# A change to a kernel

A Trainium2 kernel in Tile for eight cores. Each change is traced through the code before it is run; then its result is given, and at the end why.

## The inputs

From the reference program:

~~~python
D_MODEL = 1024
BATCH = 1
SEQ = 1024
DEPTH = 1
D_CONV = D_MODEL // 2
D_POOL = D_MODEL // 2
D_SC = D_MODEL // 2
CONV_A_K = 31
SC_K = 3
POOL_WINDOWS = (2, 4, 8, 16)
N_POOL_GROUPS = len(POOL_WINDOWS)
POOL_GROUP_DIM = D_POOL // N_POOL_GROUPS
POOL_OUT_DIM = D_MODEL // N_POOL_GROUPS
MAX_WINDOW = max(POOL_WINDOWS)
N_BRANCH = 3
PROJ_SPLITS = (D_CONV, 2 * D_CONV, 2 * D_CONV + D_POOL, 2 * D_CONV + D_POOL + D_SC,
               2 * D_CONV + D_POOL + 2 * D_SC, 2 * D_CONV + D_POOL + 3 * D_SC)
D_IN_PROJ = 2 * D_CONV + D_POOL + 3 * D_SC + N_BRANCH * D_MODEL
N_MEM = 256
XATTN_HEADS = 4
XATTN_HEAD_DIM = D_MODEL // XATTN_HEADS
MOE_GROUPS = 4
EXPERTS_PER_GROUP = 4
N_EXPERTS = MOE_GROUPS * EXPERTS_PER_GROUP
EXPERT_TOP_K = 2
D_EXPERT = D_MODEL // 4
EPS = 1e-6
kernel_name = "hybrid_gated_conv_pool_shortconv_hiermoe"
~~~

The reference program's inputs, by name, type and shape, before any split over the cores:

~~~text
x: bfloat16 [1, 1024, 1024]
mem: bfloat16 [1, 256, 1024]
norm_mix_g: bfloat16 [1, 1024]
w_in: bfloat16 [1, 1024, 6144]
conv_a_w: bfloat16 [1, 31, 512]
conv_a_b: bfloat16 [1, 512]
ln_a_g: bfloat16 [1, 512]
ln_a_b: bfloat16 [1, 512]
w_a_out: bfloat16 [1, 512, 1024]
w_pool_grp: bfloat16 [1, 4, 128, 256]
pool_scale: bfloat16 [1, 1024]
conv_c_w: bfloat16 [1, 3, 512]
w_c_out: bfloat16 [1, 512, 1024]
w_o: bfloat16 [1, 1024, 1024]
norm_x_g: bfloat16 [1, 1024]
norm_mem_g: bfloat16 [1, 1024]
w_xq: bfloat16 [1, 1024, 1024]
w_xkv: bfloat16 [1, 1024, 2048]
w_xo: bfloat16 [1, 1024, 1024]
norm_ffn_g: bfloat16 [1, 1024]
w_rg: bfloat16 [1, 1024, 4]
b_rg: bfloat16 [1, 4]
w_re: bfloat16 [1, 1024, 16]
b_re: bfloat16 [1, 16]
w_e_gate: bfloat16 [1, 16, 1024, 256]
w_e_up: bfloat16 [1, 16, 1024, 256]
w_e_down: bfloat16 [1, 16, 256, 1024]
norm_f_g: bfloat16 [1024]
~~~

## The kernel

This version passes the check below.

~~~python
from contextlib import ExitStack
from concourse import mybir, bass
AF = mybir.ActivationFunctionType
OP = mybir.AluOpType
AX = mybir.AxisListType
F32 = mybir.dt.float32
F16 = mybir.dt.float16
BF = mybir.dt.bfloat16
GROUPS = [list(range(8))]
P = 128
HALO = 32
NT = P + HALO
CAP = 48
EPS = 1e-6
QORD = (0, 2, 1, 3)
WARM0 = 9
WARM1 = 6
WARM2 = 8
WARM3 = 4
def input_shard_spec():
    return {}
def kernel(tc, ins, outs):
    nc = tc.nc
    pid = nc.sync.partition_id()
    pid_v = nc.vector.partition_id()
    V, S, G, T = nc.vector, nc.scalar, nc.gpsimd, nc.tensor
    x = ins["x"][0]
    w_in = ins["w_in"][0]
    with ExitStack() as stack:
        per = stack.enter_context(tc.sbuf_pool(name="per", bufs=1))
        wst = stack.enter_context(tc.sbuf_pool(name="wst", bufs=7))
        tmp = stack.enter_context(tc.sbuf_pool(name="tmp", bufs=2))
        pp = stack.enter_context(tc.psum_pool(name="ps", bufs=6))
        pt = stack.enter_context(tc.psum_pool(name="pt", bufs=2))
        ET = mybir.EngineType
        order = ExitStack()
        order.enter_context(tc.manual_schedule(engines={ET.PE, ET.DVE, ET.Activation, ET.Pool}))
        collectives = ExitStack()
        phase = ExitStack()
        cur_pool = [phase.enter_context(tc.sbuf_pool(name="early", bufs=1))]
        def tile(shape, dt, name, tag=None):
            return cur_pool[0].tile(shape, dt, name=name, tag=tag or name)
        def keep(shape, dt, name):
            return per.tile(shape, dt, name=name, tag=name)
        def hl(shape, name):
            return tmp.tile(shape, F16, name=name, tag="hl", bufs=6)
        def big(shape, name, dt=F32):
            return tmp.tile(shape, dt, name=name, tag="b4", bufs=5)
        def psum(shape, dt=F32):
            return pp.tile(shape, dt, name="mm", tag="mm")
        def psum_t(shape, dt=F32):
            return pt.tile(shape, dt, name="tr", tag="tr")
        def stream(shape):
            return wst.tile(shape, BF, name="wchunk", tag="wchunk")
        def load_half(t, w, c0, o0):
            nc.sync.dma_start(out=t[:, :, o0:o0 + 256], in_=w[:, c0:c0 + 256].rearrange("(k p) c -> p k c", p=P))
        def load_chunk(w, c0):
            t = stream([P, 8, 512])
            nc.sync.dma_start(out=t[:], in_=w[:, c0:c0 + 512].rearrange("(k p) c -> p k c", p=P))
            return t
        def bc(ap, n, axis):
            sh = list(ap.shape)
            sh.insert(axis, n)
            return ap.unsqueeze(axis).to_broadcast(sh)
        x_tok = tile([P, 1024], BF, "x_tok")
        nc.sync.dma_start(out=x_tok[:], in_=x[bass.ds(pid * P, P), :])
        x_hal = tile([HALO, 1024], BF, "x_hal")
        nc.sync.dma_start(out=x_hal[:], in_=x[bass.ds(((pid + 7) % 8) * P + (P - HALO), HALO), :])
        vec_at = {}
        def load_vecs(t, names, eng):
            row = 0
            for name, n in names:
                src = ins[name]
                if name == "conv_c_w":
                    src = src[0].rearrange("k (a b) -> (k a) b", b=P)
                else:
                    src = src.rearrange("o (a b) -> (o a) b", b=P)
                eng.dma_start(out=t[row:row + n, :], in_=src)
                vec_at[name] = (t, row)
                row += n
        vec_1 = keep([24, P], BF, "vec_1")
        load_vecs(vec_1, (("norm_mix_g", 8), ("conv_a_b", 4), ("conv_c_w", 12)), nc.scalar)
        vec_b = keep([124, P], BF, "vec_b")
        nc.scalar.dma_start(out=vec_b[:], in_=ins["conv_a_w"][0].rearrange("k (a b) -> (k a) b", b=P))
        wv = stream([P, 8, 512])
        wg = stream([P, 8, 512])
        for o0 in (0, 256):
            load_half(wv, w_in, o0, o0)
            load_half(wg, w_in, 512 + o0, o0)
        wu = load_chunk(w_in, 1024)
        wcx = load_chunk(w_in, 1536)
        wcc_w = load_chunk(w_in, 2560)
        mem_t = tile([P, 2, 1024], BF, "mem_t")
        nc.sync.dma_start(out=mem_t[:], in_=ins["mem"][0].rearrange("(a p) d -> p a d", p=P))
        wkv = tile([P, 8, 2, P], BF, "wkv")
        for j in range(2):
            nc.sync.dma_start(
                out=wkv[:, :, j, :],
                in_=ins["w_xkv"][0][:, bass.ds(pid * P + j * 1024, P)].rearrange("(k p) c -> p k c", p=P))
        wcb = load_chunk(w_in, 2048)
        dum = keep([P, 512], BF, "dum")
        V.memset(dum[:], 0.0)
        act0 = keep([P, 1], F32, "act0")
        S.activation(act0[:], dum[:, 0:1], AF.Tanh)
        def warm(n):
            ps = psum_t([P, 512])
            for _ in range(n):
                T.matmul(ps[:], dum[:, 0:P], dum[:], start=True, stop=True)
        idf = keep([P, P], F32, "idf")
        V.memset(idf[:], 1.0)
        G.affine_select(out=idf[:], in_=idf[:], pattern=[[-1, P]], compare_op=OP.is_equal, fill=0.0, base=0,
                        channel_multiplier=1)
        jp1 = keep([P, 16], F32, "jp1")
        G.iota(jp1[:], pattern=[[1, 16]], base=1, channel_multiplier=0, allow_small_or_imprecise_dtypes=True)
        vec_2 = keep([40, P], BF, "vec_2")
        load_vecs(vec_2, (("norm_mem_g", 8), ("pool_scale", 8), ("ln_a_g", 4), ("ln_a_b", 4), ("norm_x_g", 8),
                          ("norm_ffn_g", 8)), nc.gpsimd)
        kv = tile([P, 8, 1024], F16, "kv")
        ccx = collectives.enter_context(tc.collective(replica_groups=GROUPS, shared_outs=[kv[:]], sems=1))
        rsx = keep([P, 2], F32, "rsx")
        V.memset(rsx[:], 1.0)
        nhalf = keep([P, 2], F32, "nhalf")
        V.memset(nhalf[:], -0.5)
        ones = keep([P, P], F32, "ones")
        V.memset(ones[:], 1.0)
        mtab = keep([P, 8], F32, "mtab")
        V.memset(mtab[:], 1.0)
        V.memset(mtab[:, 0:1], 0.0)
        idb = keep([P, P], BF, "idb")
        V.tensor_copy(idb[:], idf[:])
        idh = keep([P, P], F16, "idh")
        V.tensor_copy(idh[:], idf[:])
        mask = keep([P, 1], F32, "mask")
        warm(WARM0)
        def pow_mhalf(ap):
            G.tensor_tensor(ap, ap, nhalf[:ap.shape[0], 0:ap.shape[1]], OP.pow)
        vcols = {}
        def vec_cols(t, n):
            ps = psum_t([P, n], BF)
            T.transpose(ps[:], t[:], idb[:n, :n])
            v = keep([P, n], F32, f"vcol{n}")
            V.tensor_copy(v[:], ps[:])
            vcols[id(t)] = v
        def cols(name, i, n):
            t, r = vec_at[name]
            return vcols[id(t)][:, r + i:r + i + n]
        vec_cols(vec_1, 24)
        h_hi = tile([P, 8, NT], F16, "h_hi")
        h_lo = tile([P, 8, NT], F16, "h_lo")
        sq = big([P, 1024], "sq")
        S.activation(sq[:], x_tok[:], AF.Square, accum_out=rsx[:, 0:1])
        sqh = big([P, 1024], "sqh")
        V.scalar_tensor_tensor(sqh[:HALO], x_hal[:], 1.0, x_hal[:], OP.mult, OP.mult, accum_out=rsx[:HALO, 1:2])
        V.tensor_scalar(rsx[:], rsx[:], 1.0 / 1024, EPS, OP.mult, OP.add)
        pow_mhalf(rsx[:])
        xT = keep([P, 8, P], BF, "xT")
        xps = []
        for hf in range(2):
            ps = psum([P, 4, NT], BF)
            for k in range(4):
                c = (hf * 4 + k) * P
                T.transpose(ps[:, k, HALO:NT], x_tok[:, c:c + P], idb[:])
                T.transpose(ps[:, k, 0:HALO], x_hal[:, c:c + P], idb[:HALO, :HALO])
            xps.append(ps)
        h1s = []
        def times_g(q):
            h1 = big([P, 2, NT], "h1")
            V.tensor_tensor(h1[:], xps[q // 2][:, (q % 2) * 2:(q % 2) * 2 + 2], bc(cols("norm_mix_g", q * 2, 2), NT, 2),
                            OP.mult)
            h1s.append(h1)
        V.tensor_copy(mask[:], mtab[:, bass.ds(pid_v, 1)])
        times_g(0)
        V.tensor_tensor(rsx[:, 1:2], rsx[:, 1:2], mask[:], OP.mult)
        dgx = keep([P, NT], F32, "dgx")
        V.tensor_scalar(dgx[:, HALO:], idf[:], rsx[:, 0:1], None, OP.mult)
        V.tensor_scalar(dgx[:HALO, 0:HALO], idf[:HALO, :HALO], rsx[:HALO, 1:2], None, OP.mult)
        times_g(1)
        times_g(2)
        psr = psum_t([P, NT])
        T.matmul(psr[:, HALO:], ones[:], dgx[:, HALO:], start=True, stop=True)
        T.matmul(psr[:, 0:HALO], ones[:HALO, :], dgx[:HALO, 0:HALO], start=True, stop=True)
        rb = keep([P, NT], F32, "rb")
        S.copy(rb[:], psr[:])
        for q in range(4):
            sl = slice(q * 2, q * 2 + 2)
            h1 = h1s[q]
            V.tensor_tensor(h1[:], h1[:], bc(rb[:], 2, 1), OP.mult)
            if q == 0:
                times_g(3)
            S.copy(h_hi[:, sl, :], h1[:])
            V.tensor_tensor(h_lo[:, sl, :], h1[:], h_hi[:, sl, :], OP.subtract)
        for hf in range(2):
            S.copy(xT[:, hf * 4:hf * 4 + 4, :], xps[hf][:, :, HALO:])
        def proj(out, w, c0, lo=0):
            for k in range(8):
                T.matmul(out, w[:, k, c0:c0 + P], h_hi[:, k, lo:], start=(k == 0), stop=False)
                T.matmul(out, w[:, k, c0:c0 + P], h_lo[:, k, lo:], start=False, stop=(k == 7))
        def proj_multi(pss, o, w, cs, first, lo):
            for k in range(8):
                for src in (h_hi, h_lo):
                    for ps, c in zip(pss, cs):
                        T.matmul(ps[:, o, lo:], w[:, k, c * P:c * P + P], src[:, k, lo:],
                                 start=(first and k == 0 and src is h_hi), stop=(k == 7 and src is h_lo),
                                 skip_group_check=True)
        wconv = keep([P, 124], F32, "wconv")
        imask = keep([P, 1], F32, "imask")
        V.tensor_scalar(imask[:], mask[:], -1.0, 1.0, OP.mult, OP.add)
        invc = keep([P, 4, 16], F32, "invc")
        for g, w in enumerate((2, 4, 8, 16)):
            V.tensor_scalar(invc[:, g, :], jp1[:], float(w), None, OP.min)
        V.reciprocal(invc[:], invc[:])
        for g, w in enumerate((2, 4, 8, 16)):
            V.tensor_scalar(invc[:, g, :], invc[:, g, :], -1.0 / w, imask[:], OP.add, OP.mult)
        for g, w in enumerate((2, 4, 8, 16)):
            V.tensor_scalar(invc[:, g, :], invc[:, g, :], 1.0 / w, None, OP.add)
        a_sb = tile([P, 4, NT], F32, "a_sb")
        acv = tile([P, 4, P], F32, "acv")
        def tap(c, k):
            w = wconv[:, k * 4 + c:k * 4 + c + 1]
            src = a_sb[:, c, HALO - 30 + k:HALO - 30 + k + P]
            if c < 2:
                if k == 0:
                    V.tensor_scalar(acv[:, c, :], src, w, cols("conv_a_b", c, 1), OP.mult, OP.add)
                else:
                    V.scalar_tensor_tensor(acv[:, c, :], src, w, acv[:, c, :], OP.mult, OP.add)
            elif k == 0:
                S.activation(acv[:, c, :], src, AF.Identity, scale=w, bias=cols("conv_a_b", c, 1))
            else:
                pr = tmp.tile([P, P], F32, name="cpr", tag="cpr", bufs=6)
                S.activation(pr[:], src, AF.Copy, scale=w)
                G.tensor_tensor(acv[:, c, :], acv[:, c, :], pr[:], OP.add)
        taps_v = [(c, k) for k in range(31) for c in (0, 1)]
        taps_p = [(c, k) for k in range(31) for c in (2, 3)]
        def fill(nv, np_):
            for taps, n in ((taps_p, np_), (taps_v, nv)):
                for c, k in taps[:n]:
                    tap(c, k)
                del taps[:n]
        for cp in ((0, 1), (2, 3)):
            pss = [psum([P, 2, NT]) for _ in cp]
            proj_multi(pss, 0, wv, cp, True, 2)
            proj_multi(pss, 1, wg, cp, False, 2)
            if cp[0] == 0:
                ps = psum_t([P, 124], BF)
                T.transpose(ps[:], vec_b[:], idb[:124, :124])
                V.tensor_scalar(wconv[:], ps[:], 0.5, None, OP.mult)
            else:
                fill(16, 0)
            for c, ps in zip(cp, pss):
                tg = tmp.tile([P, NT], F32, name="tg", tag="tg")
                S.activation(tg[:, 2:], ps[:, 1, 2:], AF.Tanh, scale=0.5)
                V.scalar_tensor_tensor(a_sb[:, c, 2:], tg[:, 2:], 1.0, ps[:, 0, 2:], OP.add, OP.mult)
        u = tile([P, 4, NT], F32, "u")
        PL = HALO - 16
        for g in range(0, 4, 2):
            ps = psum([P, 2, NT])
            proj(ps[:, 0, PL:], wu, g * P, PL)
            proj(ps[:, 1, PL:], wu, (g + 1) * P, PL)
            fill(8, 5)
            S.copy(u[:, g:g + 2, PL:], ps[:, :, PL:])
        vec_cols(vec_2, 40)
        rm = keep([P, 2], F32, "rm")
        for a in range(2):
            sqm = big([P, 1024], "sqm")
            S.activation(sqm[:], mem_t[:, a, :], AF.Square, accum_out=rm[:, a:a + 1])
        wcc = keep([P, 12], F32, "wcc")
        V.tensor_scalar(wcc[:], cols("conv_c_w", 0, 12), 2.0, None, OP.mult)
        cc = tile([P, 4, NT], F32, "cc")
        CL = HALO - 2
        lev = []
        for c in range(4):
            ps = psum([P, 2, NT])
            proj(ps[:, 0, CL:], wcx, c * P, CL)
            proj(ps[:, 1, CL:], wcc_w, c * P, CL)
            step = 1 << c
            cur = lev[-1] if lev else u
            nxt = tile([P, 4 - c, NT], F32, f"lev{c}")
            st = PL + 2 * step - 1
            off = 1 if lev else 0
            G.tensor_tensor(nxt[:, :, st:NT], cur[:, off:, st:NT], cur[:, off:, st - step:NT - step], OP.add)
            lev.append(nxt)
            if c == 0:
                V.tensor_scalar(rm[:], rm[:], 1.0 / 1024, EPS, OP.mult, OP.add)
                pow_mhalf(rm[:])
            fill(5, 3)
            if c == 1:
                dgm = keep([P, 2, P], F32, "dgm")
                for a in range(2):
                    V.tensor_scalar(dgm[:, a, :], idf[:], rm[:, a:a + 1], None, OP.mult)
            cx = tmp.tile([P, NT], F32, name="cx", tag="cx")
            S.copy(cx[:, CL:], ps[:, 0, CL:])
            V.tensor_tensor(cc[:, c, CL:], cx[:, CL:], ps[:, 1, CL:], OP.mult)
        m_hi = tile([P, 8, 256], F16, "m_hi")
        m_lo = tile([P, 8, 256], F16, "m_lo")
        psb = psum([P, 4, P])
        m1s = []
        def mem_lo(q4):
            sl = slice(q4 * 2, q4 * 2 + 2)
            V.tensor_tensor(m_lo[:, sl, :], m1s[q4][:], m_hi[:, sl, :], OP.subtract)
        for q4 in range(4):
            ps = psum([P, 2, 256], BF)
            for k in range(2):
                for a in range(2):
                    c = (q4 * 2 + k) * P
                    T.transpose(ps[:, k, a * P:(a + 1) * P], mem_t[:, a, c:c + P], idb[:])
            m1 = big([P, 2, 256], "m1")
            V.tensor_tensor(m1[:], ps[:], bc(cols("norm_mem_g", q4 * 2, 2), 256, 2), OP.mult)
            m1s.append(m1)
            if q4:
                mem_lo(q4 - 1)
            S.copy(m_hi[:, q4 * 2:q4 * 2 + 2, :], m1[:])
            fill(0, 3)
            proj(psb[:, q4, :], wcb, q4 * P, HALO)
        mem_lo(3)
        psr = psum_t([P, 256])
        for a in range(2):
            T.matmul(psr[:, a * P:(a + 1) * P], ones[:], dgm[:, a, :], start=True, stop=True)
        rbm = keep([P, 256], F32, "rbm")
        S.copy(rbm[:], psr[:])
        kv_my = tile([P, 1024], F16, "kv_my")
        ps = psum([P, 256])
        for k in range(8):
            T.matmul(ps[:], wkv[:, k, 0, :], m_hi[:, k, :], start=(k == 0), stop=False)
            T.matmul(ps[:], wkv[:, k, 0, :], m_lo[:, k, :], start=False, stop=(k == 7))
        fill(3, 4)
        kf = tile([P, 256], F32, "kf")
        V.tensor_tensor(kf[:], ps[:], rbm[:], OP.mult)
        S.copy(kv_my[:, 0:256], kf[:])
        V.tensor_tensor(kv_my[:, 256:512], kf[:], kv_my[:, 0:256], OP.subtract)
        ps = psum([P, 2, P])
        for a in range(2):
            for k in range(8):
                T.matmul(ps[:, a, :], m_hi[:, k, a * P:(a + 1) * P], wkv[:, k, 1, :], start=(k == 0), stop=False)
                T.matmul(ps[:, a, :], m_lo[:, k, a * P:(a + 1) * P], wkv[:, k, 1, :], start=False, stop=(k == 7))
        fill(4, 3)
        for a in range(2):
            S.activation(kv_my[:, 512 + a * P:512 + (a + 1) * P], ps[:, a, :], AF.Copy, scale=rm[:, a:a + 1])
            V.scalar_tensor_tensor(kv_my[:, 768 + a * P:768 + (a + 1) * P], ps[:, a, :], rm[:, a:a + 1],
                                   kv_my[:, 512 + a * P:512 + (a + 1) * P], OP.mult, OP.subtract)
        inc = ccx.remote_dma_broadcast_einops(kv[:], kv_my[:], remote_sem=ccx.sems[0], repeat="R p c -> S p R c")
        ccx.wait_inc(ccx.sems[0], inc, acquire=[kv[:]])
        collectives.close()
        gt = tile([P, 24, P], F32, "gt")
        ps2 = keep([P, 8], F32, "ps2")
        V.tensor_scalar(ps2[:], cols("pool_scale", 0, 8), 2.0, None, OP.mult)
        lnh = keep([P, 8], F32, "lnh")
        V.tensor_scalar(lnh[:], cols("ln_a_g", 0, 8), 0.5, None, OP.mult)
        def gate_tile(ps, wch, j):
            proj(ps[:, j, :], wch, j * P, HALO)
        def gate_evac(i, ps):
            sl = slice(i * 4, i * 4 + 4)
            S.activation(gt[:, sl, :], ps[:], AF.Tanh, scale=0.5)
            if i in (2, 3):
                b = bc(ps2[:, i * 4 - 8:i * 4 - 4], P, 2)
                V.scalar_tensor_tensor(gt[:, sl, :], gt[:, sl, :], 1.0, b, OP.add, OP.mult)
        def short_conv():
            ccv = tile([P, 4, P], F32, "ccv")
            for c in range(4):
                for k in range(3):
                    w = wcc[:, k * 4 + c:k * 4 + c + 1]
                    src = cc[:, c, CL + k:CL + k + P]
                    if k == 0:
                        V.tensor_scalar(ccv[:, c, :], src, w, None, OP.mult)
                    else:
                        V.scalar_tensor_tensor(ccv[:, c, :], src, w, ccv[:, c, :], OP.mult, OP.add)
            V.tensor_tensor(ccv[:], ccv[:], psb[:], OP.mult)
            c_hi = tile([P, 4, P], F16, "c_hi")
            c_lo = tile([P, 4, P], F16, "c_lo")
            S.copy(c_hi[:], ccv[:])
            V.tensor_tensor(c_lo[:], ccv[:], c_hi[:], OP.subtract)
            return c_hi, c_lo
        def pool_diff():
            pm = tile([P, 4, P], F32, "pm")
            for g, w in enumerate((2, 4, 8, 16)):
                V.scalar_tensor_tensor(pm[:, g, 16:], lev[g][:, 0, HALO + 16:], 1.0 / w, u[:, g, HALO + 16:],
                                       OP.mult, OP.subtract)
                V.tensor_tensor(pm[:, g, 0:16], lev[g][:, 0, HALO:HALO + 16], invc[:, g, :], OP.mult)
            V.tensor_tensor(pm[:, :, 0:16], pm[:, :, 0:16], u[:, :, HALO:HALO + 16], OP.subtract)
            p_hi = tile([P, 4, P], F16, "p_hi")
            p_lo = tile([P, 4, P], F16, "p_lo")
            S.copy(p_hi[:], pm[:])
            V.tensor_tensor(p_lo[:], pm[:], p_hi[:], OP.subtract)
            return p_hi, p_lo
        for i in (2, 3, 4, 5):
            wch = load_chunk(w_in, 3072 + i * 512)
            ps = psum([P, 4, P])
            for j in range(4):
                gate_tile(ps, wch, j)
            if i == 2:
                fill(5, 6)
            elif i == 3:
                p_hi, p_lo = pool_diff()
                fill(0, 6)
            elif i == 4:
                c_hi, c_lo = short_conv()
                fill(62, 62)
            gate_evac(i, ps)
        wp = keep([P, 4, 256], BF, "wp")
        nc.sync.dma_start(out=wp[:], in_=ins["w_pool_grp"][0].rearrange("g p c -> p g c"))
        wc = stream([P, 4, 1024])
        nc.sync.dma_start(out=wc[:], in_=ins["w_c_out"][0].rearrange("(k p) c -> p k c", p=P))
        wg0 = load_chunk(w_in, 3072)
        wg1 = load_chunk(w_in, 3072 + 512)
        wa = stream([P, 4, 1024])
        nc.sync.dma_start(out=wa[:], in_=ins["w_a_out"][0].rearrange("(k p) c -> p k c", p=P))
        mg = keep([P, 8, P], F32, "mg")
        mt = big([P, 8, P], "mt")
        for hf in range(2):
            ps = psum([P, 4, P])
            for j in range(4):
                d = hf * 4 + j
                g = d // 2
                T.matmul(ps[:, j, :], wp[:, g, (d % 2) * P:(d % 2 + 1) * P], p_hi[:, g, :], start=True, stop=False)
                T.matmul(ps[:, j, :], wp[:, g, (d % 2) * P:(d % 2 + 1) * P], p_lo[:, g, :], start=False, stop=True)
            V.tensor_tensor(mg[:, hf * 4:hf * 4 + 4, :], gt[:, 8 + hf * 4:12 + hf * 4, :], ps[:], OP.mult)
        def mm_tiles(pss, wsel, hi, lo, ks, tiles, first, last):
            for d in tiles:
                for src in (hi, lo):
                    for k in ks:
                        T.matmul(pss[d // 4][:, d % 4, :], wsel(d, k), src[:, k, :],
                                 start=(first and d % 4 == 0 and src is hi and k == ks[0]),
                                 stop=(last and src is lo and k == ks[-1]), skip_group_check=True)
        def branch_mms(wb, hi, lo, evac):
            pss = [psum([P, 4, P]) for _ in range(2)]
            for q in QORD:
                mm_tiles(pss, lambda d, k: wb[:, k, d * P:(d + 1) * P], hi, lo, range(4), (2 * q, 2 * q + 1), True, True)
                evac(q, slice(2 * q, 2 * q + 2), pss[q // 2][:, (q % 2) * 2:(q % 2) * 2 + 2, :])
        def add_branch(g0):
            def evac(q, sl, ps):
                V.scalar_tensor_tensor(mt[:, sl, :], gt[:, g0 + 2 * q:g0 + 2 * q + 2, :], 1.0, ps, OP.add, OP.mult)
                V.tensor_tensor(mg[:, sl, :], mg[:, sl, :], mt[:, sl, :], OP.add)
            return evac
        branch_mms(wc, c_hi, c_lo, add_branch(16))
        asq = big([P, 4, P], "asq")
        S.activation(asq[:], acv[:], AF.Square)
        ps = psum_t([P, 2])
        for c in range(4):
            T.matmul(ps[:, 0:1], acv[:, c, :], ones[:, 0:1], start=(c == 0), stop=(c == 3))
        for c in range(4):
            T.matmul(ps[:, 1:2], asq[:, c, :], ones[:, 0:1], start=(c == 0), stop=(c == 3))
        mv = keep([P, 2], F32, "mv")
        V.tensor_scalar(mv[:], ps[:], 1.0 / 512, None, OP.mult)
        lr = keep([P, 2], F32, "lr")
        V.tensor_tensor(lr[:, 0:1], mv[:, 0:1], mv[:, 0:1], OP.mult)
        V.tensor_tensor(lr[:, 0:1], mv[:, 1:2], lr[:, 0:1], OP.subtract)
        V.tensor_scalar(lr[:, 0:1], lr[:, 0:1], 0.0, EPS, OP.max, OP.add)
        pow_mhalf(lr[:, 0:1])
        V.tensor_tensor(lr[:, 1:2], lr[:, 0:1], mv[:, 0:1], OP.mult)
        dga = keep([P, 2, P], F32, "dga")
        for i in range(2):
            V.tensor_scalar(dga[:, i, :], idf[:], lr[:, i:i + 1], None, OP.mult)
        psg = psum([P, 4, P])
        for j in range(3):
            gate_tile(psg, wg0, j)
        ps = psum_t([P, 2, P])
        for i in range(2):
            T.matmul(ps[:, i, :], ones[:], dga[:, i, :], start=True, stop=True)
        gate_tile(psg, wg0, 3)
        gate_evac(0, psg)
        V.tensor_tensor(acv[:], acv[:], bc(ps[:, 0, :], 4, 1), OP.mult)
        V.tensor_tensor(acv[:], acv[:], bc(ps[:, 1, :], 4, 1), OP.subtract)
        ath = big([P, 4, P], "ath")
        for c in range(4):
            S.activation(ath[:, c, :], acv[:, c, :], AF.Tanh, scale=lnh[:, c:c + 1], bias=lnh[:, 4 + c:5 + c])
            V.tensor_scalar(acv[:, c, :], acv[:, c, :], cols("ln_a_g", c, 1), cols("ln_a_b", c, 1), OP.mult, OP.add)
        V.scalar_tensor_tensor(acv[:], ath[:], 1.0, acv[:], OP.add, OP.mult)
        a_hi = tile([P, 4, P], F16, "a_hi")
        a_lo = tile([P, 4, P], F16, "a_lo")
        S.copy(a_hi[:], acv[:])
        V.tensor_tensor(a_lo[:], acv[:], a_hi[:], OP.subtract)
        psg = psum([P, 4, P])
        for j in range(4):
            gate_tile(psg, wg1, j)
        gate_evac(1, psg)
        order.close()
        order.enter_context(tc.manual_schedule(engines={ET.PE}))
        def load2(w):
            return [load_chunk(w, 0), load_chunk(w, 512)]
        wo = load2(ins["w_o"][0])
        wq = load2(ins["w_xq"][0])
        wxo = load2(ins["w_xo"][0])
        wr = keep([P, 8, 20], BF, "wr")
        nc.sync.dma_start(out=wr[:, :, 0:4], in_=ins["w_rg"][0].rearrange("(k p) c -> p k c", p=P))
        nc.sync.dma_start(out=wr[:, :, 4:20], in_=ins["w_re"][0].rearrange("(k p) c -> p k c", p=P))
        br_t = keep([P, 20], BF, "br_t")
        nc.sync.dma_start(out=br_t[:, 0:4], in_=ins["b_rg"][0:1, :].to_broadcast([P, 4]))
        nc.sync.dma_start(out=br_t[:, 4:20], in_=ins["b_re"][0:1, :].to_broadcast([P, 16]))
        weg = stream([P, 2, 8, 256])
        weu = stream([P, 2, 8, 256])
        wed = stream([P, 2, 2, 1024])
        for j in range(2):
            for t, n in ((weg, "w_e_gate"), (weu, "w_e_up"), (wed, "w_e_down")):
                nc.sync.dma_start(out=t[:, j], in_=ins[n][0][bass.ds(pid + 8 * j, 1)].rearrange("o (k p) c -> p (o k) c", p=P))
        gf = keep([P, 1024], BF, "gf")
        nc.sync.dma_start(out=gf[:], in_=ins["norm_f_g"][:].unsqueeze(0).to_broadcast([P, 1024]))
        mg_hi, mg_lo = hl([P, 8, P], "mg_hi"), hl([P, 8, P], "mg_lo")
        def last_branch(q, sl, ps):
            add_branch(0)(q, sl, ps)
            S.copy(mg_hi[:, sl, :], mg[:, sl, :])
            V.tensor_tensor(mg_lo[:, sl, :], mg[:, sl, :], mg_hi[:, sl, :], OP.subtract)
        branch_mms(wa, a_hi, a_lo, last_branch)
        def mm1024(w2, hi, lo, evac, mid=None, parts=None):
            pss = [psum([P, 4, P]) for _ in range(2)]
            wsel = lambda d, k: w2[d // 4][:, k, (d % 4) * P:(d % 4 + 1) * P]
            mm_tiles(pss, wsel, hi, lo, (0, 1), range(8), True, False)
            if parts:
                parts()
            mm_tiles(pss, wsel, hi, lo, (4, 5), range(8), False, False)
            if mid:
                mid()
            for q in QORD:
                mm_tiles(pss, wsel, hi, lo, (2, 3, 6, 7), (2 * q, 2 * q + 1), False, True)
                evac(q, slice(2 * q, 2 * q + 2), pss[q // 2][:, (q % 2) * 2:(q % 2) * 2 + 2, :])
        def rms_col(sq, name, post):
            ps = psum_t([P, 1])
            for k in range(8):
                T.matmul(ps[:], sq[:, k, :], ones[:, 0:1], start=(k == 0), stop=(k == 7))
            r = keep([P, 1], F32, name)
            V.tensor_scalar(r[:], ps[:], 1.0 / 1024, EPS, OP.mult, OP.add)
            pow_mhalf(r[:])
            post(r)
        x1T = keep([P, 8, P], F32, "x1T")
        hx_hi, hx_lo = hl([P, 8, P], "hx_hi"), hl([P, 8, P], "hx_lo")
        sq1 = big([P, 8, P], "sq1")
        xg1 = big([P, 8, P], "xg1")
        def evac_x1(q, sl, ps):
            V.scalar_tensor_tensor(x1T[:, sl, :], ps, 0.25, xT[:, sl, :], OP.mult, OP.add)
            V.tensor_tensor(xg1[:, sl, :], x1T[:, sl, :], bc(cols("norm_x_g", q * 2, 2), P, 2), OP.mult)
            S.copy(hx_hi[:, sl, :], xg1[:, sl, :])
            V.tensor_tensor(hx_lo[:, sl, :], xg1[:, sl, :], hx_hi[:, sl, :], OP.subtract)
            S.activation(sq1[:, sl, :], x1T[:, sl, :], AF.Square)
        mm1024(wo, mg_hi, mg_lo, evac_x1)
        q_hi = hl([P, 8, P], "q_hi")
        q_lo = hl([P, 8, P], "q_lo")
        r1 = keep([P, 1], F32, "r1s")
        nr1 = keep([P, 1], F32, "nr1")
        def r1_post(r):
            V.tensor_scalar(r1[:], r[:], 1.0 / 16, None, OP.mult)
            V.tensor_scalar(nr1[:], r[:], -1.0 / 16, None, OP.mult)
        def evac_q(q, sl, ps):
            S.copy(q_hi[:, sl, :], ps)
            V.tensor_tensor(q_lo[:, sl, :], ps, q_hi[:, sl, :], OP.subtract)
        mm1024(wq, hx_hi, hx_lo, evac_q, mid=lambda: rms_col(sq1, "r1", r1_post))
        prob = big([P, 4, 256], "prob")
        nmx = keep([P, 4], F32, "nmx")
        den = keep([P, 4], F32, "den")
        pr = hl([P, 4, 256], "pr_hi"), hl([P, 4, 256], "pr_lo")
        pT = hl([P, 8, P], "pT_hi"), hl([P, 8, P], "pT_lo")
        o_hi, o_lo = hl([P, 8, P], "o_hi"), hl([P, 8, P], "o_lo")
        def scores(h):
            hs = slice(h, h + 1)
            ps = psum([P, 256])
            n = 0
            for qt, c0 in ((q_hi, 0), (q_hi, 256), (q_lo, 0)):
                for k in range(2):
                    r = 2 * h + k
                    T.matmul(ps[:], qt[:, r, :], kv[:, r, c0:c0 + 256], start=(n == 0), stop=(n == 5))
                    n += 1
            V.tensor_reduce(nmx[:, hs], ps[:], AX.X, OP.max)
            V.tensor_scalar(nmx[:, hs], nmx[:, hs], nr1[:], None, OP.mult)
            S.activation(prob[:, h, :], ps[:], AF.Exp, bias=nmx[:, hs], scale=r1[:], accum_out=den[:, hs])
            V.reciprocal(den[:, hs], den[:, hs])
            S.activation(pr[0][:, h, :], prob[:, h, :], AF.Copy, scale=den[:, hs])
            V.scalar_tensor_tensor(pr[1][:, h, :], prob[:, h, :], den[:, hs], pr[0][:, h, :], OP.mult, OP.subtract)
        def prob_t(h):
            for t in range(2):
                ph = psum_t([P, 2, P], F16)
                for a in range(2):
                    T.transpose(ph[:, a, :], pr[t][:, h, a * P:(a + 1) * P], idh[:])
                if t == 0:
                    V.tensor_copy(pT[t][:, 2 * h:2 * h + 2, :], ph[:])
                else:
                    S.copy(pT[t][:, 2 * h:2 * h + 2, :], ph[:])
        def pv(h):
            ps = psum([P, 2, P])
            first = True
            for t, c0 in ((0, 512), (0, 768), (1, 512)):
                for j in range(2):
                    for a in range(2):
                        T.matmul(ps[:, j, :], kv[:, 2 * h + j, c0 + a * P:c0 + (a + 1) * P], pT[t][:, 2 * h + a, :],
                                 start=first, stop=(t == 1 and a == 1), skip_group_check=True)
                        first = False
            sl = slice(2 * h, 2 * h + 2)
            S.copy(o_hi[:, sl, :], ps[:])
            V.tensor_tensor(o_lo[:, sl, :], ps[:], o_hi[:, sl, :], OP.subtract)
        for h in QORD:
            scores(h)
        prob_t(0)
        prob_t(2)
        pv(0)
        prob_t(1)
        pv(2)
        prob_t(3)
        pv(1)
        grw = keep([P, 8, 20], F32, "grw")
        V.tensor_tensor(grw[:], wr[:], bc(cols("norm_ffn_g", 0, 8), 20, 2), OP.mult)
        utri = keep([P, P], BF, "utri")
        V.memset(utri[:], 1.0)
        G.affine_select(out=utri[:], in_=utri[:], pattern=[[1, P]], compare_op=OP.is_ge, fill=0.0, base=0,
                        channel_multiplier=-1)
        slot_i = keep([P, CAP], F32, "slot_i")
        G.iota(slot_i[:], pattern=[[1, CAP]], base=1, channel_multiplier=0, allow_small_or_imprecise_dtypes=True)
        x2T = keep([P, 8, P], F32, "x2T")
        xg2 = hl([P, 8, P], "xg2")
        sq2 = big([P, 8, P], "sq2")
        def evac_x2(q, sl, ps):
            V.tensor_tensor(x2T[:, sl, :], ps, x1T[:, sl, :], OP.add)
            S.activation(sq2[:, sl, :], x2T[:, sl, :], AF.Square)
            V.tensor_tensor(xg2[:, sl, :], x2T[:, sl, :], bc(cols("norm_ffn_g", q * 2, 2), P, 2), OP.mult)
        mm1024(wxo, o_hi, o_lo, evac_x2, parts=lambda: pv(3))
        phase.close()
        late = ExitStack()
        cur_pool[0] = late.enter_context(tc.sbuf_pool(name="late", bufs=1, reuse_waits="tile"))
        x2h = tile([P, 8, P], F16, "x2h")
        G.tensor_copy(x2h[:], x2T[:])
        psl = psum([P, 20])
        for k in range(8):
            T.matmul(psl[:], x2T[:, k, :], grw[:, k, :], start=(k == 0), stop=(k == 7))
        r2 = keep([P, 1], F32, "r2s")
        rms_col(sq2, "r2", lambda r: V.tensor_copy(r2[:], r[:]))
        pstt = psum_t([P, 8, P], F16)
        for k in range(8):
            T.transpose(pstt[:, k, :], xg2[:, k, :], idh[:])
        t_tok = tile([P, 8, P], BF, "t_tok")
        S.activation(t_tok[:], pstt[:], AF.Copy, scale=r2[:])
        warm(WARM1)
        lg = tile([P, 20], F32, "lg")
        V.scalar_tensor_tensor(lg[:], psl[:], r2[:], br_t[:], OP.mult, OP.add)
        gmx = tile([P, 1], F32, "gmx")
        V.tensor_reduce(gmx[:], lg[:, 0:4], AX.X, OP.max)
        gpen = tile([P, 4], F32, "gpen")
        V.tensor_scalar(gpen[:], lg[:, 0:4], gmx[:], -1.0e30, OP.is_lt, OP.mult)
        le = tile([P, 16], F32, "le")
        V.tensor_tensor(le[:].rearrange("p (g e) -> p g e", g=4), lg[:, 4:20].rearrange("p (g e) -> p g e", g=4),
                        bc(gpen[:], 4, 2), OP.add)
        top = tile([P, 8], F32, "top")
        V.max(top[:], le[:])
        sel = tile([P, 16], BF, "sel")
        V.tensor_scalar(sel[:], le[:], top[:, 1:2], None, OP.is_ge)
        ps = psum([P, 16])
        T.matmul(ps[:], utri[:], sel[:], start=True, stop=True)
        rk = tile([P, 2, 8], F32, "rk")
        V.tensor_tensor(rk[:].rearrange("p a b -> p (a b)"), ps[:], sel[:], OP.mult)
        perm = tile([P, 2, 8, 64], BF, "perm")
        G.memset(perm[:, :, :, CAP:64], 0.0)
        xsj = [tile([P, 8, 8, CAP], BF, f"xs{j}") for j in range(2)]
        xrj = [tile([P, 8, 8, CAP], BF, f"xr{j}") for j in range(2)]
        with tc.collective(replica_groups=GROUPS, shared_outs=[t[:] for t in xrj], sems=2) as ccx:
            incs = []
            for j in range(2):
                V.tensor_tensor(perm[:, j, :, 0:CAP], bc(slot_i[:], 8, 1), bc(rk[:, j, :], CAP, 2), OP.is_equal)
                for k in range(8):
                    ps = psum([P, 8, CAP])
                    T.matmul(ps[:], t_tok[:, k, :], perm[:, j, :, 0:CAP], start=True, stop=True)
                    if k % 2:
                        S.copy(xsj[j][:, :, k, :], ps[:])
                    else:
                        V.tensor_copy(xsj[j][:, :, k, :], ps[:])
                incs.append(ccx.remote_dma_broadcast_einops(
                    xrj[j][:].rearrange("p r k c -> p r (k c)"), xsj[j][:].rearrange("p r k c -> p r (k c)"),
                    remote_sem=ccx.sems[j], rearrange="R p S f -> S p R f"))
            for j in range(2):
                ccx.wait_inc(ccx.sems[j], incs[j], acquire=[xrj[j][:]], expected_ns=4000)
        ngm = tile([P, 2], F32, "ngm")
        V.tensor_scalar(ngm[:, 0:1], gmx[:], -1.0, None, OP.mult)
        V.tensor_scalar(ngm[:, 1:2], top[:, 0:1], -1.0, None, OP.mult)
        gex = tile([P, 4], F32, "gex")
        gsm = tile([P, 1], F32, "gsm")
        S.activation(gex[:], lg[:, 0:4], AF.Exp, bias=ngm[:, 0:1], accum_out=gsm[:])
        e2 = tile([P, 1], F32, "e2")
        S.activation(e2[:], top[:, 1:2], AF.Exp, bias=ngm[:, 1:2])
        ee = tile([P, 16], F32, "ee")
        S.activation(ee[:], le[:], AF.Exp, bias=ngm[:, 1:2])
        V.scalar_tensor_tensor(e2[:], e2[:], 1.0, gsm[:], OP.add, OP.mult)
        V.reciprocal(e2[:], e2[:])
        gate = tile([P, 2, 8], F32, "gate")
        gv = gate[:].rearrange("p a b -> p (a b)")
        V.scalar_tensor_tensor(gv, ee[:], e2[:], sel[:], OP.mult, OP.mult)
        V.tensor_scalar(gv, gv, 0.5, None, OP.mult)
        pg = tile([P, 8, 2, 64], BF, "pg")
        for j in range(2):
            G.tensor_tensor(pg[:, :, j, :], perm[:, j], bc(gate[:, j, :], 64, 2), OP.mult)
        wT = tile([P, 8, P], BF, "wT")
        warm(WARM2)
        ps = psum_t([P, 8, P], BF)
        for r in range(8):
            T.transpose(ps[:, r, :], pg[:, r].rearrange("p j c -> p (j c)"), idb[:])
        V.tensor_copy(wT[:], ps[:])
        aT = tile([P, 2, 2, 8, 64], BF, "aT")
        G.memset(aT[:], 0.0)
        for j in range(2):
            for f in range(2):
                pg_ = psum([P, 8, CAP])
                pu_ = psum([P, 8, CAP])
                for w, o in ((weg, pg_), (weu, pu_)):
                    for k in range(8):
                        T.matmul(o[:], w[:, j, k, f * P:(f + 1) * P], xrj[j][:, :, k, :], start=(k == 0), stop=(k == 7))
                th = tmp.tile([P, 8, CAP], F32, name="th", tag="th")
                S.activation(th[:], pg_[:], AF.Tanh, scale=0.5)
                V.scalar_tensor_tensor(th[:], th[:], 1.0, pg_[:], OP.add, OP.mult)
                V.tensor_tensor(aT[:, j, f, :, 0:CAP], th[:], pu_[:], OP.mult)
        ND = 4
        DW = 1024 // ND
        y2 = [tile([P, 2, 8, DW], BF, f"y{i}", f"y_fa{i}") for i in range(2)]
        yq = [y2[i // 2][:, i % 2] for i in range(ND)]
        yr = [tile([P, 8, DW], BF, f"yr{i}") for i in range(ND)]
        n = 0
        with tc.collective(replica_groups=GROUPS, shared_outs=[t[:] for t in yr], sems=ND) as ccx:
            incs = []
            for i in range(ND):
                for r in range(0, 8, 2):
                    ps = psum([P, 2, DW])
                    for rr in range(2):
                        for f in range(2):
                            for j in range(2):
                                T.matmul(ps[64 * j:64 * j + 64, rr, :], aT[:, j, f, r + rr, :],
                                         wed[:, j, f, i * DW:(i + 1) * DW], start=(f == 0), stop=(f == 1))
                    if n % 2:
                        S.copy(yq[i][:, r:r + 2], ps[:])
                    else:
                        V.tensor_copy(yq[i][:, r:r + 2], ps[:])
                    n += 1
                incs.append(ccx.remote_dma_broadcast_einops(
                    yr[i][:], yq[i], remote_sem=ccx.sems[i], rearrange="R p S d -> S p R d"))
            for i in range(ND):
                ccx.wait_inc(ccx.sems[i], incs[i], acquire=[yr[i][:]], expected_ns=2000)
        pso = []
        ssf = tile([P, ND], F32, "ssf")
        for i in range(ND):
            ps = psum([P, DW])
            for j in range(DW // P):
                T.matmul(ps[:, j * P:(j + 1) * P], x2h[:, i * (DW // P) + j, :], idh[:], start=(j == 0), stop=False,
                         skip_group_check=True)
            pso.append(ps)
            if i == 0:
                warm(WARM3)
        for i in range(ND):
            ps = pso[i]
            for r in range(8):
                T.matmul(ps[:], wT[:, r, :], yr[i][:, r, :], start=False, stop=(r == 7), skip_group_check=True)
            sqf = big([P, DW], "sqf")
            S.activation(sqf[:], ps[:], AF.Square, accum_out=ssf[:, i:i + 1])
        rf = tile([P, 1], F32, "rf")
        V.tensor_reduce(rf[:], ssf[:], AX.X, OP.add)
        V.tensor_scalar(rf[:], rf[:], 1.0 / 1024, EPS, OP.mult, OP.add)
        pow_mhalf(rf[:])
        fin = [tile([P, 512], BF, f"fin{hf}") for hf in range(2)]
        fa = [tile([P, 8, 512], BF, f"fa{hf}", f"y_fa{hf}") for hf in range(2)]
        with tc.collective(replica_groups=GROUPS, shared_outs=[t[:] for t in fa], sems=2) as ccx:
            incs = []
            for hf in range(2):
                for i in range(2):
                    d0 = i * DW
                    V.scalar_tensor_tensor(fin[hf][:, d0:d0 + DW], pso[hf * 2 + i][:], rf[:],
                                           gf[:, hf * 512 + d0:hf * 512 + d0 + DW], OP.mult, OP.mult)
                incs.append(ccx.remote_dma_broadcast_einops(
                    fa[hf][:], fin[hf][:], remote_sem=ccx.sems[hf], repeat="R p d -> S p R d"))
            for hf in range(2):
                ccx.wait_inc(ccx.sems[hf], incs[hf], acquire=[fa[hf][:]])
        ov = outs[0][0].rearrange("(r p) d -> p r d", p=P)
        nc.sync.dma_start(out=ov[:, :, 0:512], in_=fa[0][:])
        nc.scalar.dma_start(out=ov[:, :, 512:1024], in_=fa[1][:])
        late.close()
        order.close()
~~~

## The check

Each version is built for the chip and then run in the instruction-level simulator with its race detector on. The run must end, and the outputs must be finite and agree with the reference within bounds. A version can fail by a data race, a semaphore race, a deadlock, NaN or inf, wrong values, a read of memory that it has not written, or a refusal by the build. The simulator fills memory that was never written with NaN and refuses most reads of bytes that still belong to an earlier tile. Tile gives a tile its slot at its first write; tiles of one tag take their slots in the order in which the code first writes them, while other ready work may be reordered; a deadlock over slots is found when the kernel is built. The race detector takes semaphore waits and drains, with what follows from them, as order. Queue order serves between TensorE's matmuls and transposes, except in the row-tile case below; on another engine it does not order a compute instruction's write after an earlier compute instruction's read, whatever the distance. It also counts as data races, when nothing orders them, two engines on one PSUM bank and 32-partition quadrant, reads included; two matmuls from different row tiles of one tiling mode into one bank and quadrant; and two Pool instructions in which different Q7 cores both read or both write the same 16 partitions, the cores being counted from each operand's start partition. A wait on an engine's compute instruction covers its earlier compute instructions. Most reads of SBUF or PSUM bytes last written under another tensor's name are refused, padding included.

## Change 1, to the kernel above

~~~diff
--- before.py
+++ after.py
@@ -1,5 +1,6 @@
 from contextlib import ExitStack
 from concourse import mybir, bass
+from concourse.replica_groups import get_cc_xor_peer_info
 AF = mybir.ActivationFunctionType
 OP = mybir.AluOpType
 AX = mybir.AxisListType
@@ -644,7 +645,7 @@
         perm = tile([P, 2, 8, 64], BF, "perm")
         G.memset(perm[:, :, :, CAP:64], 0.0)
         xsj = [tile([P, 8, 8, CAP], BF, f"xs{j}") for j in range(2)]
-        xrj = [tile([P, 8, 8, CAP], BF, f"xr{j}") for j in range(2)]
+        xrj = [tile([P, 8, 8, CAP], BF, f"xr{j}", f"xr_fa{j}") for j in range(2)]
         with tc.collective(replica_groups=GROUPS, shared_outs=[t[:] for t in xrj], sems=2) as ccx:
             incs = []
             for j in range(2):
@@ -745,20 +746,33 @@
         V.tensor_scalar(rf[:], rf[:], 1.0 / 1024, EPS, OP.mult, OP.add)
         pow_mhalf(rf[:])
         fin = [tile([P, 512], BF, f"fin{hf}") for hf in range(2)]
-        fa = [tile([P, 8, 512], BF, f"fa{hf}", f"y_fa{hf}") for hf in range(2)]
+        fa = [tile([P, 7, 512], BF, f"fa{hf}", f"xr_fa{hf}") for hf in range(2)]
+        for t in fa:
+            for r in range(7):
+                G.memset(t[:, r, :], 0.0)
+        ov = outs[0][0].rearrange("(r p) d -> p r d", p=P)
         with tc.collective(replica_groups=GROUPS, shared_outs=[t[:] for t in fa], sems=2) as ccx:
-            incs = []
             for hf in range(2):
                 for i in range(2):
                     d0 = i * DW
                     V.scalar_tensor_tensor(fin[hf][:, d0:d0 + DW], pso[hf * 2 + i][:], rf[:],
                                            gf[:, hf * 512 + d0:hf * 512 + d0 + DW], OP.mult, OP.mult)
-                incs.append(ccx.remote_dma_broadcast_einops(
-                    fa[hf][:], fin[hf][:], remote_sem=ccx.sems[hf], repeat="R p d -> S p R d"))
-            for hf in range(2):
-                ccx.wait_inc(ccx.sems[hf], incs[hf], acquire=[fa[hf][:]])
-        ov = outs[0][0].rearrange("(r p) d -> p r d", p=P)
-        nc.sync.dma_start(out=ov[:, :, 0:512], in_=fa[0][:])
-        nc.scalar.dma_start(out=ov[:, :, 512:1024], in_=fa[1][:])
+            for arm in tc.SwitchCoreId([ET.Pool]):
+                rank = arm.logical % 8
+                if rank:
+                    to = get_cc_xor_peer_info(arm.logical, rank, node_id_4=arm.node_id_4)
+                    for hf in range(2):
+                        ccx.remote_dma(fa[hf][:, rank - 1, :], fin[hf][:], remote_sem=ccx.sems[hf], pid=to.peer_pid,
+                                       routing_id=to.peer_routing_id, dma_engine_mask=to.peer_dma_mask)
+                else:
+                    ccx.wait_entry_barrier(synchronizes=[t[:] for t in fa])
+                    inc = sum(get_cc_xor_peer_info(arm.logical + r, r, node_id_4=arm.node_id_4).peer_dma_mask.bit_count()
+                              for r in range(1, 8))
+                    for hf in range(2):
+                        ccx.wait_inc(ccx.sems[hf], inc, acquire=[fa[hf][:]])
+        for hf, eng in enumerate((nc.sync, nc.scalar)):
+            ds = slice(hf * 512, hf * 512 + 512)
+            eng.dma_start(out=ov[:, 0, ds], in_=fin[hf][:])
+            eng.dma_start(out=ov[:, 1:8, ds], in_=fa[hf][:])
         late.close()
         order.close()
~~~

### Trace

1. Hunks, in order.
 - Hunk 1 imports `get_cc_xor_peer_info`, used only in the last section.
 - Hunk 2 gives `xrj[j]` the tag `xr_fa{j}`.
 - Hunk 3 shapes `fa[hf]` as [P, 7, 512] in tag `xr_fa{hf}` and zeroes it with seven Pool memsets per half. It moves `ov` up and replaces the all-to-all broadcast with a `tc.SwitchCoreId([ET.Pool])`. In that switch ranks 1 to 7 send `fin` to a peer and rank 0 waits. The two output DMAs become four. Semaphores touched: `ccx.sems[0]`, `ccx.sems[1]`. No PSUM bank changes owner.

2. Space. `xrj[j]` is 8·8·48 bf16 = 6144 bytes per partition, and `fa[hf]` is 7·512·2 = 7168. Each `xr_fa` slot is therefore 7168 bytes, 2048 more over both tags. Tags `y_fa0/1` stay at 8192, because y2 is 2·8·256·2 = 8192. The `late` pool adds up as follows:
 - x2h and t_tok 4096, perm 2048, xs 12288, xr_fa 14336;
 - pg and wT 4096, aT 4096, y 16384, yr 16384, fin 2048;
 - under 1 KiB of small tiles.

 The total is about 76 KB. The `early` pool, closed by `phase.close()` before `late` opens, holds about 83 KB (kv 16384, gt 12288, mem/wkv 8192, m_hi/m_lo 8192, and the rest). The peak was set by `early`, so the growth costs nothing.

3. Slot reuse: can `fa[0]`'s memset land on `xrj[0]` while it is still in use? The writers of `xrj[0]` are the remote DMAs of the second collective, and `ccx.wait_inc(ccx.sems[j], incs[j], acquire=[xrj[j][:]])` waits for all of them. The readers are the expert matmuls `xrj[j][:, :, k, :]`. The first write to `fa[0]` is `G.memset(t[:, 0, :], 0.0)`, and the slot is granted once those accessors are released. None of those matmuls depends on `fa`, `rf` or `fin`, so no cycle over slots forms. The scheduler may pull the memset ahead of `pow_mhalf(rf[:])`, but it still stands after the gate and up matmuls. With bufs=1 and first-write order xr then fa, nothing blocks.

4. The Pool memsets: r = 0 writes columns 0–511, r = 3 writes 1536–2047, r = 6 writes 3072–3583, and 7·512 = 3584 is the whole tile. All start at partition 0, so core k always serves partitions 16k to 16k+15, and the elements are disjoint in any case. The target is SBUF, legal for Pool. Every byte of `fa` is thus written under the name `fa` on every core, which closes the never-written question for ranks 1 to 7, where no remote data arrive.

5. Indices. Rank 1 writes `fa[hf][:, 0, :]` on its peer, rank 4 slice 3, rank 7 slice 6. The peer is core `arm.logical` XOR rank. With eight cores, 1^1 = 0, 4^4 = 0 and 7^7 = 0, so all target rank 0. The store `ov[:, 1:8, ds]` takes slice s into block s+1, so rank r's tokens land in block r. Rank 0's own tokens go by `ov[:, 0, ds]` from `fin[hf]`. Tokens were loaded from `x[bass.ds(pid * P, P), :]`, so block r belongs to rank r. The shapes [P, 7, 512] and [P, 512] match. The four DRAM regions are disjoint, so sync and scalar need no mutual order.

6. Can a peer's write reach rank 0 before rank 0's memset has finished, and be overwritten with zeros? The collective is opened with `shared_outs=[t[:] for t in fa]`, after the memsets in code. The passing broadcasts likewise have no explicit barrier line on the sending side, so the sender's wait lies inside the library's own calls. Rank 0 sends nothing, and carries `ccx.wait_entry_barrier(synchronizes=[t[:] for t in fa])` for itself. The collective's body is not printed; the printed lines name exactly the tiles that need the order, and both halves are listed.

7. Semaphore count. Sender r uses the mask from `get_cc_xor_peer_info(arm.logical, rank, ...)`. Rank 0 sums `bit_count()` over `(arm.logical + r, r)` for r = 1..7. For r = 1 the receiver calls with (0+1, 1), the very arguments sender 1 uses. The same holds for r = 4 and r = 7. The total expected is the sum of engines over seven senders, per half. The Trainium skill's DMA page says each participating engine posts a strongly ordered +1 after its data and that SWDGE posts one from all 16; how a remote DMA's mask narrows that is not stated there. Taking one increment per engine in the mask, the wait needs the full sum, so no early arrivals can stand in for missing ones. The halves have separate semaphores, so half 1 cannot satisfy half 0's wait.

8. Deadlock: ranks 1 to 7 issue two sends and leave the arm; they wait for no data. Rank 0 sends nothing and waits for seven senders. Each sender's `fin` depends on `rf`, `pso` and the earlier collective, none of which depends on rank 0's wait. No cycle.

9. `fin` has two readers now: the remote DMA and the local `ov[:, 0, ds]` store. Both read, and the vector writes of both halves precede them as Tile dependencies. `fa` is read by the store after the switch, behind rank 0's `acquire`. The removed `incs` list goes with its removed waits; no leftover wait uses it.

10. Values on ranks 1 to 7: such a core stores its own `fin` into block 0 and zeros into blocks 1 to 7. These are finite, but not the reference result. Is that a fault? It is one only if every core's output is compared. On rank 0 the full result is assembled. Which core's output the check takes is not in the printed lines. `input_shard_spec` returns an empty map, and no line shows an output gathered from several cores. The zero fill serves only to define bytes on cores that receive nothing, which fits an output taken from rank 0.

11. Weighing. Space, slots, indices, counts and order close on rank 0. The riskiest new access is the remote write into `fa[hf][:, rank - 1, :]` beside rank 0's memsets; the collective's `shared_outs` and the sender's wait of step 6 close it. The remaining doubt is step 10, which would show as wrong values if all eight outputs were compared. The forecast is a pass, with that as the main alternative.

Verdict before the run: it passes the check (chance of passing: 62 in 100).

### Result

The version passed the check.

## Why change 1 passed

A near version read memory that it had not written, or went out of bounds:

~~~text
concourse.bass_interp.WorkerFailure: Worker process crashed during simulation: 2 (exit code 1), 3 (exit code 1), 5 (exit code 1), 6 (exit code 1)
Worker 2 raised RuntimeError: Attempt to read data for sbuf tensor fa1_2887 (id: 247) accessed memory that's potentially conflicting with
- y1_2647 (line 43, id: 233)
(The other workers' errors are in this exception's `raised`, and on stderr.)
~~~

From that version to this one:

~~~diff
--- before.py
+++ after.py
@@ -646,5 +646,5 @@
         G.memset(perm[:, :, :, CAP:64], 0.0)
         xsj = [tile([P, 8, 8, CAP], BF, f"xs{j}") for j in range(2)]
-        xrj = [tile([P, 8, 8, CAP], BF, f"xr{j}") for j in range(2)]
+        xrj = [tile([P, 8, 8, CAP], BF, f"xr{j}", f"xr_fa{j}") for j in range(2)]
         with tc.collective(replica_groups=GROUPS, shared_outs=[t[:] for t in xrj], sems=2) as ccx:
             incs = []
@@ -747,5 +747,8 @@
         pow_mhalf(rf[:])
         fin = [tile([P, 512], BF, f"fin{hf}") for hf in range(2)]
-        fa = [tile([P, 7, 512], BF, f"fa{hf}", f"y_fa{hf}") for hf in range(2)]
+        fa = [tile([P, 7, 512], BF, f"fa{hf}", f"xr_fa{hf}") for hf in range(2)]
+        for t in fa:
+            for r in range(7):
+                G.memset(t[:, r, :], 0.0)
         ov = outs[0][0].rearrange("(r p) d -> p r d", p=P)
         with tc.collective(replica_groups=GROUPS, shared_outs=[t[:] for t in fa], sems=2) as ccx:
~~~

The easiest place to break is the store `eng.dma_start(out=ov[:, 1:8, ds], in_=fa[hf][:])` on ranks 1 to 7. Those cores receive nothing into `fa`, yet the store sits after the switch and runs on every core.

In the near version `fa` took the slot of the y tiles (`f"y_fa{hf}"`) and had no memset. Only rank 0's bytes were rewritten, by its peers. On worker 2 the store read `fa1` where the bytes were last written as `y1`, which is what the message names: `fa1_2887` against `y1_2647`. The rule comes from the stated check: most reads of bytes last written under another tensor's name are refused.

`G.memset(t[:, r, :], 0.0)` for r in 0 to 6 writes all 3584 columns of both halves under the name `fa` on every core, so the store reads zeros there. The tag move to `xr_fa{hf}` lets the memsets wait for the expert matmuls that read `xrj`, instead of for the y sends. Alone it would leave the bytes under the name of `xrj`, so by the same rule the memset is the line that cures the message.

On rank 0, `ccx.wait_inc(ccx.sems[hf], inc, acquire=[fa[hf][:]])` only declares a count. The store, a later reader of `fa`, waits after the join for the largest total over the arms, so it follows the seven sends.

On a chip. No chip run of this version is shown, and a pass in the simulator leaves that open.

The trace in hindsight. The forecast was right. Step 4 decided it: the memsets define every byte of `fa` on cores that receive nothing.

Step 8, "Rank 0 sends nothing and waits for seven senders", is false of the engine: `wait_inc` executes nothing there, and later readers of `fa` carry the wait. Step 3's "waits for all of them" is false in the same way: the matmuls that read `xrj` carry that wait. Step 9's "behind rank 0's `acquire`" is incomplete: the store after the join takes the padded largest total on every core.

Step 2's `early` figure, "about 83 KB", is right: the tiles it lists total 45056 bytes, and x_tok, x_hal, h_hi/h_lo, a_sb, acv, u, cc, the lev tiles and the others bring it to 83712, above the roughly 76 KB of `late`.

Steps 6 and 7 rested on the unseen collective body and mask; the pass settles both for the simulator. Step 10's doubt is settled too.

To carry over. When an all-to-all push becomes a gather to one core but the store still runs on every core, check that each byte the other cores read is written under that tile's own name, not left from the slot's earlier tile.
